# A change to a kernel

A Trainium2 kernel in raw Bass. Each change is traced through the code before it is run; then its result is given, and at the end why.

## The inputs

From the reference program:

~~~python
D_MODEL = 1024
BATCH = 1
SEQ = 256
DEPTH = 2
CHUNK = 64
N_A = DEPTH // 2
N_B = DEPTH - N_A
N_DENSE = (DEPTH + 1) // 2
N_MOE = DEPTH // 2
GMLP_CHUNK = 128
A_FFN = 6 * D_MODEL
A_HALF = A_FFN // 2
A_GROUPS = 8
A_GROUP_DIM = A_HALF // A_GROUPS
B_HEAD_DIM = 64
B_HEADS = D_MODEL // B_HEAD_DIM
Q_BLOCK = 128
D_FF = ((8 * D_MODEL // 3 + 255) // 256) * 256
N_EXPERTS = 8
TOP_K = 2
D_EXPERT = 7 * D_MODEL // 2
RMS_EPS = 1e-6
NEG_INF = -1e30
DEPTH_2 = 1
MIX_WIDTH = D_MODEL
ATT_HEADS = 8
ATT_HEAD_DIM = 64
ATT_W = ATT_HEADS * ATT_HEAD_DIM
ROPE_DIM = ATT_HEAD_DIM // 4
ROPE_THETA = 500000.0
MOBA_BLOCK = 256
MOBA_TOPK = 3
Q_BLOCK_2 = 64
MLSTM_HEADS = 4
MLSTM_QK_DIM = 64
MLSTM_V_DIM = 128
ML_QK_W = MLSTM_HEADS * MLSTM_QK_DIM
ML_V_W = MLSTM_HEADS * MLSTM_V_DIM
MLSTM_CHUNK = 64
D_FF_2 = 4 * D_MODEL
EPS = 1e-6
IN_SPLITS = (ATT_W, ATT_W, ATT_W, ML_QK_W, ML_QK_W, ML_V_W, ML_V_W, MLSTM_HEADS, MLSTM_HEADS)
_drawn_inputs = setup_inputs
def setup_inputs(seed=0):
    out = dict(first_inputs(seed))
    for name, value in second_inputs(seed + 1).items():
        if name != "x":
            out[name + "_2"] = value
    return out
def setup_inputs(seed=0):
    import zlib
    import numpy as np
    out = dict(_drawn_inputs(seed))
    spreads = {}
    factors = {'kv_norm_g': 8.0,
     'kv_b_f': 2.775,
     'k_norm_g': 2.831,
     'b_norm_g': 3.402,
     'q_norm_g': 8.0,
     'b_igate_2': 64.0,
     'g_mlstm_out_2': 66.917,
     'g_mix_post_2': 54.525,
     'g_mlp_pre_2': 55.826,
     'g_mlp_post_2': 84.64,
     'm_norm_g': 4.067}
    for name, (base, spread) in spreads.items():
        noise = np.random.default_rng([zlib.crc32(name.encode()), seed]).standard_normal(out[name].shape)
        drawn = base * np.exp(spread * noise) if base else spread * noise
        out[name] = __import__('jax').numpy.asarray(drawn.astype(out[name].dtype))
    for name, factor in factors.items():
        out[name] = (out[name] * factor).astype(out[name].dtype)
    return out
~~~

## The kernel

This version passes the check below. Parts that the changes do not touch are left out, as marked.

~~~python
from contextlib import ExitStack
import math
import numpy as np
import concourse.bass as bass
from concourse import mybir
ALU = mybir.AluOpType
ACT = mybir.ActivationFunctionType
F32 = mybir.dt.float32
I32 = mybir.dt.int32
U32 = mybir.dt.uint32
F32R = mybir.dt.float32r
AX_X = mybir.AxisListType.X
P = 128
S = 256
NT = S // P
D = 1024
KD = D // P
BANK = 512
SLAB = KD * BANK
SLOTS = 7
EPS = 1e-6
MASKED = -1e30
# ... lines 23 to 31 left out
HEADS = 16
# ... lines 33 to 36 left out
ROW = GA + D
E = 8
D_EXP = 3584
UPS = D_EXP // BANK
DOWNS = D_EXP // (4 * P)
# ... lines 42 to 52 left out
for _p in range(DOWNS - 1):
    ORDER += [("up", _p + 1), ("down", _p)]
ORDER.append(("down", DOWNS - 1))
UP_PARTS, DOWN_PARTS = 4, 2
UNITS_OF = [(kind, s, part) for kind, s in ORDER for part in range(UP_PARTS if kind == "up" else DOWN_PARTS)]
UNIT = SLAB // 2
# ... lines 59 to 65 stand in the diff
TURN_OF = {what: g for g, what in enumerate(TURNS)}
RAW, HIGH = 8, 4
DENSE_FIRST, MOE_AFTER = {}, 97
QKVG = ("K", "Q", "V", "K", "Q", "V", "G", "G")
HEAD_SLABS = tuple(s for s in range(len(QKVG)) if QKVG[s] in "KQ")
STEPS = 2 * HEADS + 3
# ... lines 72 to 76 left out
    at = 16 * s + 4 * q + kk
# ... lines 78 to 132 left out
        self.eng, self.sem, self.n, self.offset = eng, sem, 0, 0
    def then(self, ins):
        ins.then_inc(self.sem, 1)
        self.n += 1
        self.eng.wait_ge(self.sem, self.offset + self.n)
def build(nc, t, out):
    with ExitStack() as ctx:
        def sb(name, shape, dt=F32):
            return ctx.enter_context(nc.sbuf_tensor(name, shape, dt))
        def sem(name):
            return ctx.enter_context(nc.semaphore(name))
        arena_at = -(-nc.sbuf_base // 32) * 32
        ctx.enter_context(nc.sbuf_tensor("arena", [P, SLOTS * SLAB + NT * ROW + 32 * S + KD * S + 8], F32))
        def place(cols, at, name, dt):
# ... lines 147 to 157 left out
        work_all = place(NT * ROW, SLOTS * SLAB, "work_all", F32)
# ... lines 159 to 170 left out
        upto = sb("upto", [P, P])
        ones = sb("ones", [P, P])
        iota = sb("iota", [P, P])
        gains = sb("gains", [P, 74])
        w_forget = sb("w_forget", [P, KD, HEADS])
        w_router = sb("w_router", [P, KD, E])
# ... lines 177 to 180 left out
        routing = sb("routing", [P, 160])
        cum = routing[:, 0:2 * HEADS]
        indices = sb("indices", [P, 2, 8], U32)
        rounds_i = sb("rounds_i", [P, 2], I32)
# ... lines 185 to 190 left out
        G = [ctx.enter_context(nc.psum_tensor(f"G{i}", [P, BANK], F32)) for i in range(4)]
        SM = [ctx.enter_context(nc.psum_tensor(f"SM{i}", [P, BANK], F32)) for i in range(2)]
# ... lines 193 to 196 left out
        xn = xn_all[:, :].rearrange("p (c n) -> p c n", c=NT)
        xT = xT_all[:, :].rearrange("p (k s) -> p k s", s=S)
# ... lines 199 to 216 left out
        ss = stats[:, 0:2]
        rstd = stats[:, 2:4]
# ... lines 219 to 233 left out
        GC = {"a": 0, "f": 8, "kv": 16, "b": 24, "m": 32, "pre2": 40, "mlp2": 48, "mix": 56, "bs": 64, "kq": 72}
# ... lines 235 to 243 left out
        vector_step = sem("vector_step")
        scalar_step = sem("scalar_step")
        gain_rows_ready = sem("gain_rows_ready")
        h_ready = sem("h_ready")
# ... lines 248 to 250 left out
        squares_ready = sem("squares_ready")
        rstd_ready = sem("rstd_ready")
        xn_ready = sem("xn_ready")
        turned = sem("turned")
        turned_copied = [sem("turned_copied_v"), sem("turned_copied_s")]
# ... lines 256 to 263 left out
        small_full = sem("small_full")
        z_ready = sem("z_ready")
        ez_ready = sem("ez_ready")
        ez1_ready = sem("ez1_ready")
        ln_ready = sem("ln_ready")
# ... lines 269 to 275 stand in the diff
        relu_ready = sem("relu_ready")
        relu2_ready = sem("relu2_ready")
        post_squares = sem("post_squares")
# ... lines 279 to 398 left out
        att1, att2 = Attention("att1"), Attention("mix")
# ... lines 400 to 420 left out
        gather_full = sem("gather_full")
        gathered = [sem("gathered_s"), sem("gathered_v")]
# ... lines 423 to 436 left out
        pick = work_all[:, 1280:1536].rearrange("p (c s) -> p c s", c=NT)
        y_lo = work_r[:, 1536:2560]
        e_silu = work_all[:, 2560:3072]
        e_hid = work_all[:, 3072:4096].rearrange("p (b n) -> p b n", b=2)
        e_hT_hi = work_r[:, 4096:5120].rearrange("p (b n) -> p b n", b=2)
        e_hT_lo = work_r[:, 5120:6144].rearrange("p (b n) -> p b n", b=2)
# ... lines 443 to 449 stand in the diff
        rank = routing[:, 64:64 + NT * COLS].rearrange("p (c e) -> p c e", c=NT)
        gate = routing[:, 100:100 + NT * COLS].rearrange("p (c e) -> p c e", c=NT)
        tmp8 = routing[:, 136:144]
        gap = routing[:, 144:146]
        g1 = routing[:, 146:148]
        g2 = routing[:, 148:150]
        total = routing[:, 150:151]
        roundsf = routing[:, 151:152]
# ... lines 458 to 471 left out
        def running_sums(pe, x, n):
            nc.tensor.matmul(SM[1][:, 0:n], upto[:, :], x[:, 0, :], start=True, stop=True)
            nc.tensor.matmul(SM[1][:, n:2 * n], ones[:, :], x[:, 0, :], start=True, stop=False)
            return nc.tensor.matmul(SM[1][:, n:2 * n], upto[:, :], x[:, 1, :], start=False, stop=True)
        v_squared = sem("v_squared")
        gap_diff = sem("gap_diff")
        def log_sigmoid(dve, V, steps, z, w, dst, ez_ready, ez1_ready, ln_ready, logf_ready, n, z_ready):
# ... lines 479 to 482 left out
            V.scalar_tensor_tensor(out=dst, in0=z, scalar=0.0, in1=w, op0=ALU.min, op1=ALU.subtract).then_inc(logf_ready, 1)
# ... lines 484 to 489 left out
        def e_consumed(eng, it, n):
            kind, s, part = UNITS_OF[n]
# ... lines 492 to 505 left out
        def e_make_hi(act, it, n):
            act.wait_ge(e_landed[n % RAW_E // 2], it * (64 * (UNITS // RAW_E)) + 64 * (n // RAW_E + 1))
            if n >= max(HI_ROUNDS):
                e_consumed(act, it, max(m for m in range(n) if HI_PLACE[m % UNITS] == HI_PLACE[n % UNITS]))
            elif n >= LEAD:
                act.wait_ge(down_used, it * (2 * DOWNS - 1))
                act.wait_ge(y_full, it * 2)
            nc.scalar.copy(e_hi_unit(n), e_raw(n, e_arrived)).then_inc(e_hi, 1)
        def e_make_lo(dve, it, n):
            dve.wait_ge(e_hi, it * UNITS + (n + 1))
            nc.vector.tensor_tensor(e_raw(n, e_low), e_raw(n, e_arrived), e_hi_unit(n).bitcast(F32), ALU.subtract
                                    ).then_inc(e_lo, 1)
# ... lines 518 to 534 left out
        def _(sp):
# ... lines 536 to 542 left out
            def load(n):
                ph = phase_of(n)
                u = n - ph.first
                half, s, w = u % 2, u // 2, ph.width
# ... lines 547 to 568 left out
            def fill(e, n):
                kind, s, part = UNITS_OF[n]
# ... lines 571 to 620 left out
        def _(pool):
# ... lines 622 to 639 left out
            for name, src in (("f", t["f_norm_g"][0]), ("kv", t["kv_norm_g"]),
                              ("b", t["b_norm_g"][0]), ("m", t["m_norm_g"][0]), ("pre2", t["g_mix_pre_2"][0]),
                              ("mlp2", t["g_mlp_pre_2"][0])):
                pool.dma_start(row(name, KD), src.rearrange("(k p) -> k p", p=P)).then_inc(gain_rows_landed, 16)
# ... lines 644 to 648 left out
            pool.dma_start(gain_rows[GC["kq"] + 1:GC["kq"] + 2, 0:HD], t["q_norm_g"]).then_inc(gain_rows_landed, 16)
            pool.dma_start(ws_raw, t["a_w_spatial"][0].rearrange("g i j -> i g j")).then_inc(spatial_landed, 16)
            pool.dma_start(w_forget[:, :, :], kv_w[:, :, 2 * D:2 * D + HEADS]).then_inc(small_landed, 16)
# ... lines 652 to 654 left out
            pool.dma_start(b_forget[:, :], t["kv_b_f"].rearrange("(a n) -> a n", a=1).to_broadcast([P, HEADS])
                          ).then_inc(small_landed, 16)
            pool.dma_start(b_if[:, 0:ML_H], t["b_igate_2"].to_broadcast([P, ML_H])).then_inc(small_landed, 16)
            pool.dma_start(b_if[:, ML_H:2 * ML_H], t["b_fgate_2"].to_broadcast([P, ML_H])).then_inc(small_landed, 16)
            pool.dma_start(pos_i[:, :], t["positions_2"][0].rearrange("(c p) -> p c", p=P),
# ... lines 660 to 666 stand in the diff
            pool.wait_ge(rounds_ready, 1)
            rounds = pool.value_load(rounds_i[0:1, 0:1], min_val=1, max_val=2)
            with pool.Fori(0, rounds * E) as it:
                pool.wait_ge(index_ready, it + 1)
                pool.wait_ge(gather_full, it * 2 + 2)
                pool.sem_inc(rows_asked, 1)
                pool.indirect_dma_start(xn[:, 0, :], None, saved_rows, bass.IndirectOffsetOnAxis(token_of[:, :], 0)
                                        ).then_inc(rows_landed, 16)
        @block.scalar
        def _(act):
            steps = Steps(act, scalar_step)
            roots = [0]
            def take_root(w):
                roots[0] += 1
                act.wait_ge(variance_ready, roots[0])
                nc.scalar.activation(root[:, 0:w], variance[:, 0:w], ACT.Sqrt).then_inc(root_ready, 1)
            act.dma_start(gain_rows[0:KD, :], t["a_norm_g"][0].rearrange("(k p) -> k p", p=P)).then_inc(first_rows_landed, 16)
# ... lines 684 to 693 stand in the diff
                    at = slice(c * P, (c + 1) * P)
                    if gc is None:
                        ins = nc.scalar.copy(xT_hi[:, 4 * j:4 * j + 4, at], T[j][:, :].rearrange("p (k s) -> p k s", k=4))
                    else:
                        for k in range(4 * j, 4 * j + 4):
                            ins = nc.scalar.mul(xT_hi[:, k, at], T[j][:, k % 4 * P:(k % 4 + 1) * P], gains[:, gc + k:gc + k + 1])
# ... lines 700 to 707 left out
            def scaled_high(c):
                for j in range(2):
                    act.wait_ge(scaled_ready, 2 * c + j + 1)
                    at = slice(c * P, (c + 1) * P)
                    nc.scalar.copy(xT_hi[:, 4 * j:4 * j + 4, at], x_scaled[:, 4 * j:4 * j + 4, at]).then_inc(split_copied, 1)
# ... lines 713 to 724 left out
            def spatial_copies():
                act.wait_ge(turned, base + 2)
# ... lines 727 to 737 left out
            def gelu_v(s, c):
                act.wait_ge(av.full, 2 * s + c + 1)
                act.wait_ge(rstd_ready, c + 1)
                nc.scalar.activation(work[:, c, s * GDIM:(s + 1) * GDIM], G[2 * (s % 2) + c][:, 0:GDIM], ACT.Gelu,
                                     scale=rstd[:, c:c + 1]).then_inc(av.done, 1)
# ... lines 743 to 800 left out
            def qk_copy(s, c):
                n = 2 * s + c
                what, half = QKVG[s], QKVG[:s].count(QKVG[s])
# ... lines 804 to 816 left out
                else:
                    if s == 6 and c == 0:
                        act.wait_ge(half_rstd_ready, 1)
                    nc.scalar.activation(work[:, c, GA + half * BANK:GA + (half + 1) * BANK], G[c][:, :], ACT.Tanh,
                                         scale=half_rstd[:, c:c + 1]).then_inc(qk.done, 1)
# ... lines 822 to 827 left out
            def step(u):
                w = u - 2
                if 0 <= w < 2 * HEADS:
                    g = TURN_NO[w]
                    act.wait_ge(turned, qk_base + g + 1)
                    if w >= 4:
                        act.wait_ge(att1.out_full, w - 3)
                    nk = P * (w % 2 + 1)
                    nc.scalar.copy(turned_p[:, w % 4, 0:nk], T[g % 2][:, 0:nk]).then_inc(turned_copied[g % 2], 1)
                if u < 2 * HEADS:
                    nk = P * (u % 2 + 1)
                    act.wait_ge(att1.max_ready, u + 1)
                    nc.scalar.activation(p_of(u, nk), G[2 + u % 2][:, 0:nk], ACT.Exp, scale=-1.0,
                                         bias=nmax[:, u:u + 1], accum_out=rowsum[:, u:u + 1]).then_inc(att1.p_ready, 1)
            for s in range(qk.slabs):
                for q in range(4):
                    for kk in range(4):
# ... lines 845 to 856 left out
                        if (s, q, kk) == (0, 2, 3):
                            softplus(act, steps, xn[:, 1, 512:512 + 32], xn[:, 1, 544:544 + 32], z_ready, ez_ready, ez1_ready, ln_ready, 1)
            qk_copy(qk.slabs - 1, 1)
            base = qk_base + len(TURN_NO)
            def gated_high(j):
                act.wait_ge(turned, base + j + 1)
                nc.scalar.copy(hT_hi[:, 2 * j:2 * j + 2, :], T[j % 2][:, :].rearrange("p (k s) -> p k s", k=2)).then_inc(split_copied, 1)
            for j in range(4):
# ... lines 865 to 886 stand in the diff
                if what == "route":
                    ins = nc.scalar.copy(routeT, T[1][:, 0:2 * P])
                else:
# ... lines 890 to 897 stand in the diff
            with act.Fori(0, rounds * E) as it:
                for n in range(0, UNITS, 2):
                    kind, s, part = UNITS_OF[n]
# ... lines 901 to 906 stand in the diff
                        if s == 1:
                            e_turn(it, "route")
                    if kind == "up" and part:
# ... lines 910 to 917 stand in the diff
                    nc.scalar.copy(y_hi[:, b * BANK:(b + 1) * BANK], SM[b][:, :]).then_inc(y_hi_ready, 1)
            base = 0
            norm(12, turned2, base, GC["pre2"])
            act.dma_start(post_gain1, t["g_mix_post_2"].to_broadcast([P, D])).then_inc(post_landed[0], 16)
            base += 4
            pr_base = base
            def pr_copy(s, c):
                act.wait_ge(pr.full, 2 * s + c + 1)
                if s == 0:
                    act.wait_ge(rstd_ready, 8 + c + 1)
                dst = work[:, c, s * BANK:(s + 1) * BANK]
                if s < pr.slabs - 1:
                    nc.scalar.mul(dst, G[c][:, :], rstd[:, c:c + 1]).then_inc(pr.done, 1)
                else:
                    act.wait_ge(half_rstd_ready, 2)
                    nc.scalar.activation(dst, G[c][:, :], ACT.Tanh, scale=half_rstd[:, c:c + 1]).then_inc(pr.done, 1)
            def turn2_copies(at):
                what = TURNS2_AT.get(at - 1, ("",))
                if what[0] == "h":
                    g = TURN2_NO["h", what[2]]
                    act.wait_ge(turned2, pr_base + g + 1)
                    second_head_copy(nc.scalar.copy, nc.scalar.mul, what[2], T[g % 2]).then_inc(turned2_copied[g % 2], 1)
# ... lines 940 to 944 left out
            def step2(u):
                w = u - 2
                if 0 <= w < UNITS2:
                    g, nk = TURN2_NO["p", w], scores2(w)[2]
                    act.wait_ge(turned2, pr_base + g + 1)
                    if w >= 4:
                        act.wait_ge(att2.out_full, w - 3)
# ... lines 952 to 964 left out
                if 2 * ATT_H <= w < UNITS2:
# ... lines 966 to 970 left out
                    nc.scalar.activation(xn[:, 1, m % 4 * ML_V:(m % 4 + 1) * ML_V], work[:, q, 512 + hd * ML_V:512 + (hd + 1) * ML_V], ACT.Square,
                                         accum_out=hss[:, m:m + 1]).then_inc(out_squared, 1)
# ... lines 973 to 995 left out
            def post_norm_squares(full, c):
                for b in (2 * c, 2 * c + 1):
                    act.wait_ge(down_full, full + b + 1)
                    nc.scalar.activation(xn[:, c, (b % 2) * BANK:(b % 2 + 1) * BANK], G[b][:, :], ACT.Square,
                                         accum_out=ss4[:, b:b + 1]).then_inc(post_squares, 1)
# ... lines 1001 to 1037 left out
        def _(pe):
            def turn(tf, tc, g, blocks):
                if not isinstance(g, int) or g >= 2:
                    pe.wait_ge(tc[par(g)], half(g))
                at = 0
                for src in blocks:
                    k = src.shape[-1]
                    ins = nc.tensor.transpose(T[par(g)][0:k, at:at + P], src, ident[:, :])
                    at += P
                ins.then_inc(tf, 1)
            def par(g):
                return g % 2 if isinstance(g, int) else g.par
            def half(g):
# ... lines 1051 to 1224 left out
            def chunk_ready(base, per, tc):
                def ready(k):
# ... lines 1227 to 1230 left out
            def added_turns(ready, base, c):
                tile_turns(tf, tc, base, c, ready)
# ... lines 1233 to 1337 left out
                    pe.wait_ge(tc[k // 2 % 2], (base + k // 2) // 2 + 1)
            att_parts = (lambda k, c: hT_hi[:, k, c * P:(c + 1) * P], lambda k, c: hT_hi[:, HEADS + k, c * P:(c + 1) * P])
# ... lines 1340 to 1363 stand in the diff
                for c in range(NT):
                    ins = nc.tensor.matmul(T[0][:, 0:1], pick[:, c, :], token[:, c:c + 1], start=(c == 0), stop=(c == NT - 1))
                ins.then_inc(index_full, 1)
            def turn_rows(it):
                pe.wait_ge(rows_landed, it * 16 + 16)
                for k in range(KD):
                    ins = nc.tensor.transpose(G[2 + k // 4][:, k % 4 * P:(k % 4 + 1) * P], xn[:, 0, k * P:(k + 1) * P], ident[:, :])
                    if k % 4 == 3:
                        ins.then_inc(gather_full, 1)
# ... lines 1373 to 1378 left out
            def e_turn(it, what):
# ... lines 1380 to 1390 left out
                else:
                    pe.wait_ge(e_turned_lo, it * DOWNS + (0 if g < 2 else 1 if g == 2 else g - 2))
                for n, src in enumerate(blocks):
                    ins = nc.tensor.transpose(T[g % 2][:, n * P:(n + 1) * P], src, ident[:, :])
# ... lines 1395 to 1410 stand in the diff
                        for kk in range(2):
                            k = 2 * part + kk
                            for b in range(2):
                                at = slice((2 * kk + b) * BANK, (2 * kk + b + 1) * BANK)
                                ins = three_products(G[2 * (s % 2) + b][:, :], xg_hi[:, k * P:(k + 1) * P],
                                                     xg_lo[:, k * P:(k + 1) * P], w_hi[:, at], w_lo[:, at], k == 0, k == KD - 1)
# ... lines 1417 to 1432 left out
                    else:
# ... lines 1434 to 1437 left out
                        if part == 0:
                            pe.wait_ge(e_turned_lo, it * DOWNS + (s + 1))
                        final = s == DOWNS - 1 and part == 1
                        pe.wait_ge(e_lo, it * UNITS + (n + 1))
                        for kk in range(2):
                            k = 2 * part + kk
                            for b in range(2):
                                at = slice(kk * D + b * BANK, kk * D + (b + 1) * BANK)
                                ins = three_products(SM[b][:, :], e_hT_hi[:, s % 2, k * P:(k + 1) * P],
# ... lines 1447 to 1449 left out
                                    ins.then_inc(y_full, 1)
                        if not final:
# ... lines 1452 to 1458 stand in the diff
            tf, tc = turned2, turned2_copied
            base = 0
            pe.wait_ge(e_turned_lo, rounds * (E * DOWNS))
            def added_turns2(ready, base, c):
                tile_turns(tf, tc, base, c, ready)
            pr_base = base + 4
            def gate_logits():
# ... lines 1466 to 1468 left out
                ins.then_inc(small_full, 1)
            def gate_sums():
                pe.wait_ge(logf_ready, 2)
                running_sums(pe, xn[:, 1, 576:576 + 8].rearrange("p (c n) -> p c n", c=NT), ML_H).then_inc(small_full, 1)
# ... lines 1473 to 1490 left out
            def step2(u):
                if u < UNITS2:
                    hd, q, nk = scores2(u)
                    bank = G[2 + u % 2]
# ... lines 1495 to 1626 left out
        def _(dve):
# ... lines 1628 to 1631 left out
            def even_turn(tf, tc, g, copy):
                dve.wait_ge(tf, g + 1)
                copy(T[0]).then_inc(tc[0], 1)
# ... lines 1635 to 1655 left out
            def norm_rstd(c):
                squared[0] += 1
                dve.wait_ge(squares_ready, squared[0])
                tile_rstd(c).then_inc(rstd_ready, 1)
                dve.wait_ge(rstd_ready, squared[0])
# ... lines 1661 to 1716 left out
            def add_down(full, c):
                for b in (2 * c, 2 * c + 1):
                    dve.wait_ge(down_full, full + b + 1)
                    dst = h[:, c, (b % 2) * BANK:(b % 2 + 1) * BANK]
                    V.tensor_tensor(dst, dst, G[b][:, :], ALU.add).then_inc(h_ready, 1)
# ... lines 1722 to 1848 left out
                hidden_low(tc, fu.slabs - 1, c, 2)
            base += 2 * fu.slabs
            rest_low(fo)
# ... lines 1852 to 1857 stand in the diff
            sum_parts(tc, base)
            V.tensor_scalar(half_rstd, rstd, 0.5, None, ALU.mult).then_inc(half_rstd_ready, 1)
            heads = lambda c, at: work[:, c, at:at + HEADS * AUG].rearrange("p (h e) -> p h e", e=AUG)
            z = xn[:, 1, 512:544].rearrange("p (c n) -> p c n", c=NT)
# ... lines 1862 to 1865 left out
            def forget():
                dve.wait_ge(small_full, 1)
# ... lines 1868 to 1874 left out
            def head_sums(s, c):
# ... lines 1876 to 1878 left out
                V.tensor_reduce(head_ss[:, p * 16 + 8 * c:p * 16 + 8 * (c + 1)], sq, AX_X, ALU.add).then_inc(head_summed, 1)
# ... lines 1880 to 1884 left out
            def head_norms(p):
# ... lines 1886 to 1897 left out
                which, half = p % 2, p // 2
# ... lines 1899 to 1915 left out
            def step(u):
                if u < 2 * HEADS:
# ... lines 1918 to 1920 left out
                    V.tensor_tensor_reduce(out=G[2 + q][:, 0:nk], in0=G[2 + q][:, 0:nk], in1=causal[:, P * (1 - q):S],
                                           scale=-1.0, scalar=-MASKED, op0=ALU.add, op1=ALU.min,
                                           accum_out=nmax[:, u:u + 1]).then_inc(att1.max_ready, 1)
# ... lines 1924 to 1959 left out
            def gated_low2(j):
                high_parts[0] += 1
                dve.wait_ge(split_copied, high_parts[0])
                V.tensor_tensor(hT_hi[:, HEADS + 2 * j:HEADS + 2 * j + 2, :], T[j % 2][:, :].rearrange("p (k s) -> p k s", k=2),
                                hT_hi[:, 2 * j:2 * j + 2, :].bitcast(F32), ALU.subtract).then_inc(tc[j % 2], 1)
# ... lines 1965 to 1968 left out
            for j in (2, 3):
                gated_low2(j)
# ... lines 1971 to 2030 stand in the diff
                expert_hidden_free(dve, it, p)
# ... lines 2032 to 2040 stand in the diff
            with dve.Fori(0, rounds * E) as it:
                for n in range(0, UNITS, 2):
                    kind, s, part = UNITS_OF[n]
                    if (kind, s, part) == ("up", 4, 0):
                        dve.wait_ge(index_full, it + 1)
                        V.tensor_copy(token_of[:, :], T[0][:, 0:1]).then_inc(index_ready, 1)
                    for ahead in (n + LEAD, n + LEAD + 1):
# ... lines 2048 to 2053 stand in the diff
                            dve.wait_ge(scatter_full, it * 4 + 2 * c + b + 1)
                            dst = h[:, c, b * BANK:(b + 1) * BANK]
                            V.scalar_tensor_tensor(out=dst, in0=SM[b][:, :], scalar=gate[:, c, bass.ds(it, 1)], in1=dst,
                                                   op0=ALU.mult, op1=ALU.add).then_inc(scatter_added, 1)
                    if kind == "up" and part == 0 and s:
                        e_turn(it, s - 1)
                    if kind == "up" and part:
# ... lines 2061 to 2064 left out
                            dve.wait_ge(e_turned, it * len(TURNS))
                        V.tensor_tensor(e_hid[:, s % 2, :], e_silu, G[2 * (s % 2) + 1][:, :], ALU.mult
                                        ).then_inc(up_read, 1)
# ... lines 2068 to 2075 stand in the diff
                    V.tensor_tensor(y_lo[:, at], SM[b][:, :], y_hi[:, at].bitcast(F32), ALU.subtract).then_inc(y_lo_ready, 1)
            def last_added(c):
                for b in range(2):
                    dve.wait_ge(last_scatter, 2 * c + b + 1)
                    dst = h[:, c, b * BANK:(b + 1) * BANK]
                    V.scalar_tensor_tensor(out=dst, in0=(G[2 + b] if c else SM[b])[:, :], scalar=gate[:, c, bass.ds(rounds * E, 1)],
                                           in1=dst, op0=ALU.mult, op1=ALU.add).then_inc(h_ready, 1)
# ... lines 2083 to 2088 left out
            V.tensor_scalar(half_rstd, rstd, 0.5, None, ALU.mult).then_inc(half_rstd_ready, 1)
# ... lines 2090 to 2092 left out
            def gate_sums():
                dve.wait_ge(small_full, 4)
# ... lines 2095 to 2099 left out
            def gate_columns():
                dve.wait_ge(small_full, 5)
# ... lines 2102 to 2137 left out
            def step2(u):
                if u < UNITS2:
# ... lines 2140 to 2142 left out
                    V.tensor_tensor_reduce(out=G[2 + u % 2][:, 0:nk], in0=G[2 + u % 2][:, 0:nk], in1=causal[:, P * (1 - q):S],
                                           scale=-1.0, scalar=-MASKED if m < 0 else minus_bsum[:, m:m + 1], op0=ALU.add, op1=ALU.min,
                                           accum_out=nmax[:, u:u + 1]).then_inc(att2.max_ready, 1)
# ... lines 2146 to 2301 left out
~~~

## The check

Each version is built for the chip and then run in the instruction-level simulator with its race detector on. The run must end, and the outputs must be finite and agree with the reference within bounds. A version can fail by a data race, a semaphore race, a deadlock, NaN or inf, wrong values, a read of memory that it has not written, or a refusal by the build. The simulator fills memory that was never written with NaN and refuses most reads of bytes that still belong to an earlier tile.

## Change 1, to the kernel above

~~~diff
--- before.py
+++ after.py
@@ -59,7 +59,7 @@
 UNITS = len(UNITS_OF)
 RAW_E = 2 * SLOTS
 HI_ROUNDS = [5] * 6 + [4] * 3
-HI_PLACE = [place for r in HI_ROUNDS for place in range(r)]
+HI_PLACE = [(1, 3, 0, 2, 4)[place] for r in HI_ROUNDS for place in range(r)]
 LEAD = 2
 assert UPS == DOWNS and UNITS % RAW_E == 0 and len(HI_PLACE) == UNITS
 TURNS = ["route" if _g == 1 else (_g if _g == 0 else _g - 1) for _g in range(DOWNS + 1)]
@@ -269,7 +269,9 @@
         logf_ready = sem("logf_ready")
         aug_ready = sem("aug_ready")
         gap_exp = sem("gap_exp")
-        mask_ready = sem("mask_ready")
+        sel_ready = sem("sel_ready")
+        ranks_full = sem("ranks_full")
+        row_gains_landed = sem("row_gains_landed")
         rounds_ready = sem("rounds_ready")
         angle_ready = sem("angle_ready")
         sines_ready = sem("sines_ready")
@@ -443,7 +445,9 @@
         xg_hi = work_r[:, 6144:6144 + KD * P]
         xg_lo = work_r[:, 7168:7168 + KD * P]
         COLS = 2 * E + 1
-        logit = routing[:, 0:16].rearrange("p (c e) -> p c e", c=NT)
+        best = routing[:, 0:16].rearrange("p (c e) -> p c e", c=NT)
+        row_gains = xn[:, 1, :]
+        unused = work_all[:, 6144:6144 + D]
         top8 = routing[:, 16:32].rearrange("p (c e) -> p c e", c=NT)
         topi = routing[:, 32:48].rearrange("p (c e) -> p c e", c=NT)
         sel = routing[:, 48:64].rearrange("p (c e) -> p c e", c=NT)
@@ -660,7 +664,9 @@
                           allow_slow_non_contiguous=True).then_inc(small_landed, 16)
             nc.gpsimd.iota(token[:, :], pattern=[[P, NT]], base=0, channel_multiplier=1,
                            allow_small_or_imprecise_dtypes=True).then_inc(token_ready, 1)
-            pool.wait_ge(xn_ready, NT)
+            pool.wait_ge(att1.out_full, 2 * HEADS)
+            pool.dma_start(row_gains, t["m_norm_g"].to_broadcast([P, D])).then_inc(row_gains_landed, 16)
+            pool.wait_ge(xn_ready, 4)
             for c in range(NT):
                 pool.dma_start(saved_rows[c * P:(c + 1) * P, :], xn[:, c, :]).then_inc(rows_saved, 16)
             pool.wait_ge(rows_saved, 16 * NT)
@@ -684,10 +690,10 @@
             def odd_turn(tf, tc, g, copy):
                 act.wait_ge(tf, g + 1)
                 copy(T[1]).then_inc(tc[1], 1)
-            def square(c, ready=None):
+            def square(c, ready=None, junk=None):
                 if ready is not None:
                     act.wait_ge(h_ready, ready)
-                nc.scalar.activation(xn[:, c, :], h[:, c, :], ACT.Square, accum_out=ss[:, c:c + 1]).then_inc(squares_ready, 1)
+                nc.scalar.activation(xn[:, c, :] if junk is None else junk, h[:, c, :], ACT.Square, accum_out=ss[:, c:c + 1]).then_inc(squares_ready, 1)
             def high_turn(tf, g, c, gc):
                 for j in range(2):
                     act.wait_ge(tf, g + j + 1)
@@ -865,22 +871,27 @@
                 gated_high(j)
             base += 4
             rest_high(bo)
+            for n in range(LEAD):
+                e_make_hi(act, 0, n)
+            def router_copy(c):
+                odd_turn(turned, turned_copied, base + 2 * c + 1, lambda bank: nc.scalar.copy(
+                    xT[:, 4:8, c * P:(c + 1) * P], bank[:, :].rearrange("p (k s) -> p k s", k=4)))
+            square(0, 8 + 2, unused)
+            take_root(1)
+            router_copy(0)
+            router_copy(1)
+            square(1, 8 + 4, unused)
+            take_root(1)
+            base += 4
+            act.wait_ge(gap_diff, 1)
+            act.wait_ge(rstd_ready, 8)
             for c in range(NT):
-                square(c, 8 + 2 * c + 2)
-                take_root(1)
-                odd_turn(turned, turned_copied, base + 2 * c + 1, lambda bank: [
-                    nc.scalar.mul(xT[:, k, c * P:(c + 1) * P], bank[:, k % 4 * P:(k % 4 + 1) * P], gains[:, GC["m"] + k:GC["m"] + k + 1])
-                    for k in range(4, 8)][-1])
-            base += 4
-            act.wait_ge(gap_diff, 2)
-            nc.scalar.activation(gap, gap, ACT.Exp).then_inc(gap_exp, 1)
+                ins = nc.scalar.activation(gap[:, c:c + 1], gap[:, c:c + 1], ACT.Exp, scale=rstd[:, c:c + 1])
+            ins.then_inc(gap_exp, 1)
             def gather_copy(it):
                 for half in range(2):
                     act.wait_ge(gather_full, it * 2 + (half + 1))
-                    for k in range(4 * half, 4 * half + 4):
-                        ins = nc.scalar.mul(xg_hi[:, k * P:(k + 1) * P], G[2 + half][:, (k % 4) * P:(k % 4 + 1) * P],
-                                            gains[:, GC["m"] + k:GC["m"] + k + 1])
-                ins.then_inc(gathered[0], 1)
+                    nc.scalar.copy(xg_hi[:, half * BANK:(half + 1) * BANK], G[2 + half][:, :]).then_inc(gathered[0], 1)
             def e_turn(it, what):
                 g = TURN_OF[what]
                 act.wait_ge(e_turned, it * len(TURNS) + g + 1)
@@ -890,8 +901,6 @@
                     expert_hidden_free(act, it, what)
                     ins = nc.scalar.copy(e_hT_hi[:, what % 2, :], T[g % 2][:, :])
                 ins.then_inc(e_turned_hi, 1)
-            for n in range(LEAD):
-                e_make_hi(act, 0, n)
             gather_copy(0)
             act.wait_ge(rounds_ready, 1)
             rounds = act.value_load(rounds_i[0:1, 0:1], min_val=1, max_val=2)
@@ -901,6 +910,7 @@
                     for ahead in (n + LEAD, n + LEAD + 1):
                         e_make_hi(act, it, ahead)
                         if (kind, s, ahead) == ("down", DOWNS - 2, n + LEAD):
+                            gather_copy(it + 1)
                             e_turn(it, DOWNS - 1)
                     if kind == "up" and part == 0 and s:
                         e_turn(it, s - 1)
@@ -910,8 +920,6 @@
                         act.wait_ge(up_full, it * UPS + s + 1)
                         act.wait_ge(up_read, it * UPS + s + 2)
                         nc.scalar.activation(e_silu, G[2 * (s % 2)][:, :], ACT.Silu).then_inc(e_silu_ready, 1)
-                    if kind == "down" and s == DOWNS - 2:
-                        gather_copy(it + 1)
                 act.wait_ge(scatter_full, it * 4 + 4)
                 for b in range(2):
                     act.wait_ge(y_full, it * 2 + b + 1)
@@ -1340,24 +1348,33 @@
             after = base + 4
             split_down(bo, *att_parts, att_ready, other=lambda: added_turns(8, after, 0))
             base = after
-            for c in range(NT):
-                if c:
-                    added_turns(8, base, c)
+            def router(c):
                 for j in range(2):
                     pe.wait_ge(tc[j], base // 2 + c + 1)
                 chunks(SM[c][:, 0:E], xT, c, w_router, E).then_inc(logits_full, 1)
+            def later_turn(j):
+                pe.wait_ge(h_ready, 8 + 2 + j + 1)
+                turn(tf, tc, base + 2 + j, [h[:, 1, k * P:(k + 1) * P] for k in range(4 * j, 4 * j + 4)])
+            later_turn(0)
+            router(0)
+            later_turn(1)
+            router(1)
             base += 4
-            pe.wait_ge(mask_ready, 1)
-            running_sums(pe, sel, E)
-            nc.tensor.matmul(SM[1][:, 2 * E:3 * E], ones[:, :], sel[:, 0, :], start=True, stop=False)
-            nc.tensor.matmul(SM[1][:, 2 * E:3 * E], ones[:, :], sel[:, 1, :], start=False, stop=True).then_inc(small_full, 1)
-            def gather(it):
-                for k in range(KD):
+            pe.wait_ge(sel_ready, 1)
+            nc.tensor.matmul(G[0][:, 0:E], upto[:, :], sel[:, 0, :], start=True, stop=True)
+            nc.tensor.matmul(G[0][:, E:2 * E], ones[:, :], sel[:, 0, :], start=True, stop=False)
+            pe.wait_ge(sel_ready, 2)
+            nc.tensor.matmul(G[0][:, E:2 * E], upto[:, :], sel[:, 1, :], start=False, stop=True).then_inc(ranks_full, 1)
+            nc.tensor.matmul(G[0][:, 2 * E:3 * E], ones[:, :], sel[:, 0, :], start=True, stop=False)
+            nc.tensor.matmul(G[0][:, 2 * E:3 * E], ones[:, :], sel[:, 1, :], start=False, stop=True).then_inc(small_full, 1)
+            def gather():
+                for half in range(2):
                     for c in range(NT):
-                        ins = nc.tensor.matmul(G[2 + k // 4][:, (k % 4) * P:(k % 4 + 1) * P], xn[:, c, k * P:(k + 1) * P],
-                                               pick[:, c, :], start=(c == 0), stop=(c == NT - 1))
-                    if k % 4 == 3:
-                        ins.then_inc(gather_full, 1)
+                        pe.wait_ge(xn_ready, half + 1 if c == 0 else half + 3)
+                        for k in range(4 * half, 4 * half + 4):
+                            ins = nc.tensor.matmul(G[2 + half][:, k % 4 * P:(k % 4 + 1) * P], xn[:, c, k * P:(k + 1) * P],
+                                                   pick[:, c, :], start=(c == 0), stop=(c == NT - 1))
+                    ins.then_inc(gather_full, 1)
             def next_tokens(it):
                 pe.wait_ge(pick_ready, it + 2)
                 pe.wait_ge(e_turned_lo, it * DOWNS + 2)
@@ -1395,16 +1412,15 @@
                 ins.then_inc(e_turned, 1)
             pe.wait_ge(token_ready, 1)
             pe.wait_ge(pick_ready, 1)
-            pe.wait_ge(xn_ready, NT)
-            gather(0)
+            gather()
             pe.wait_ge(rounds_ready, 1)
             rounds = pe.value_load(rounds_i[0:1, 0:1], min_val=1, max_val=2)
             with pe.Fori(0, rounds * E) as it:
-                for q in range(2):
-                    pe.wait_ge(gathered[q], it + 1)
                 for n, (kind, s, part) in enumerate(UNITS_OF):
                     w_hi, w_lo = e_hi_unit(n), e_raw(n, e_low)
                     if kind == "up":
+                        if s == 0 and part % 2 == 0:
+                            pe.wait_ge(gathered[1], it * 2 + (part // 2 + 1))
                         if part == 0:
                             pe.wait_ge(up_read, it * UPS + s + 1)
                         pe.wait_ge(e_lo, it * UNITS + (n + 1))
@@ -1452,7 +1468,7 @@
                             ins.then_inc(down_used, 1)
             for b in range(2):
                 pe.wait_ge(y_lo_ready, rounds * (2 * E) + 2)
-                pe.wait_ge(gathered[b], rounds * E + 1)
+                pe.wait_ge(gathered[b], rounds * (2 * E) + 2)
             pe.wait_ge(e_turned_hi, rounds * (E * len(TURNS)))
             scatter(0, last_scatter, SM)
             scatter(1, last_scatter, G[2:4])
@@ -1852,6 +1868,8 @@
             dve.wait_ge(small_landed, 16 * 7)
             V.tensor_tensor(w_forget[:, :, :], w_forget[:, :, :],
                             gains[:, GC["kv"]:GC["kv"] + KD].rearrange("p (k n) -> p k n", n=1).to_broadcast([P, KD, HEADS]), ALU.mult)
+            V.tensor_tensor(w_router[:, :, :], w_router[:, :, :],
+                            gains[:, GC["m"]:GC["m"] + KD].rearrange("p (k n) -> p k n", n=1).to_broadcast([P, KD, E]), ALU.mult)
             norm(tc, None, lambda c: add_down(4, c), after=qk)
             base += 4
             qk_base = base
@@ -1971,60 +1989,55 @@
             base += 4
             rest_low(bo)
             for c in range(NT):
-                add_down(8, c)
-                norm_rstd(c)
-                even_turn(tf, tc, base + 2 * c, lambda bank: [
-                    V.tensor_scalar(xT[:, k, c * P:(c + 1) * P], bank[:, k * P:(k + 1) * P], gains[:, GC["m"] + k:GC["m"] + k + 1],
-                                    None, ALU.mult) for k in range(4)][-1])
-            base += 4
-            for c in range(NT):
                 steps.then(V.memset(rank[:, c, 2 * E:COLS], -1000.0))
+            V.memset(gate[:, :, 0:1], 0.0)
             V.memset(y_hi.bitcast(F32), 0.0)
             V.memset(y_lo.bitcast(F32), 0.0).then_inc(y_lo_ready, 1)
             V.memset(routeT.bitcast(F32), 0.0).then_inc(y_lo_ready, 1)
-            for c in range(NT):
+            for n in range(LEAD):
+                e_make_lo(dve, 0, n)
+            def router_copy(c):
+                even_turn(tf, tc, base + 2 * c, lambda bank: V.tensor_copy(
+                    xT[:, 0:4, c * P:(c + 1) * P], bank[:, :].rearrange("p (k s) -> p k s", k=4)))
+            def normed(c, half):
+                at = slice(half * BANK, (half + 1) * BANK)
+                V.scalar_tensor_tensor(out=xn[:, c, at], in0=h[:, c, at], scalar=rstd[:, c:c + 1], in1=row_gains[:, at],
+                                       op0=ALU.mult, op1=ALU.mult).then_inc(xn_ready, 1)
+            def choose(c):
                 dve.wait_ge(logits_full, c + 1)
-                steps.then(V.tensor_scalar(logit[:, c, :], SM[c][:, 0:E], rstd[:, c:c + 1], None, ALU.mult))
-                steps.then(V.max(top8[:, c, :], logit[:, c, :]))
-                steps.then(V.max_index(indices[:, c, :], top8[:, c, :], logit[:, c, :]))
+                logit = SM[c][:, 0:E]
+                steps.then(V.max(top8[:, c, :], logit))
+                steps.then(V.max_index(indices[:, c, :], top8[:, c, :], logit))
                 steps.then(V.tensor_copy(topi[:, c, :], indices[:, c, :]))
-                V.tensor_tensor(gap[:, c:c + 1], top8[:, c, 1:2], top8[:, c, 0:1], ALU.subtract).then_inc(gap_diff, 1)
-            for c in range(NT):
-                V.tensor_scalar(xn[:, c, :], h[:, c, :], rstd[:, c:c + 1], None, ALU.mult).then_inc(xn_ready, 1)
-            dve.wait_ge(gap_exp, 1)
-            steps.then(V.tensor_scalar(g1, gap, 1.0, None, ALU.add))
-            steps.then(V.reciprocal(g1, g1))
-            steps.then(V.tensor_tensor(g2, gap, g1, ALU.mult))
-            for c in range(NT):
-                steps.then(V.tensor_scalar(sel[:, c, :], iota[:, 0:E], topi[:, c, 0:1], None, ALU.is_equal))
-                steps.then(V.tensor_scalar(tmp8, iota[:, 0:E], topi[:, c, 1:2], None, ALU.is_equal))
-                steps.then(V.tensor_scalar(gate[:, c, 1:E + 1], sel[:, c, :], g1[:, c:c + 1], None, ALU.mult))
-                steps.then(V.scalar_tensor_tensor(out=gate[:, c, 1:E + 1], in0=tmp8, scalar=g2[:, c:c + 1], in1=gate[:, c, 1:E + 1],
-                                                  op0=ALU.mult, op1=ALU.add))
-                steps.then(V.tensor_tensor(sel[:, c, :], sel[:, c, :], tmp8, ALU.add))
-                steps.then(V.tensor_copy(gate[:, c, E + 1:2 * E + 1], gate[:, c, 1:E + 1]))
-            V.memset(gate[:, :, 0:1], 0.0).then_inc(mask_ready, 1)
-            dve.wait_ge(small_full, 3)
-            for c in range(NT):
-                steps.then(V.tensor_tensor(rank[:, c, 0:E], sel[:, c, :], SM[1][:, c * E:(c + 1) * E], ALU.mult))
-                steps.then(V.tensor_scalar(rank[:, c, 0:E], rank[:, c, 0:E], -1.0, None, ALU.add))
-                steps.then(V.tensor_scalar(rank[:, c, E:2 * E], rank[:, c, 0:E], float(-P), None, ALU.add))
-            steps.then(V.tensor_reduce(total, SM[1][:, 2 * E:3 * E], AX_X, ALU.max))
-            steps.then(V.tensor_scalar(roundsf, total, float(P), 1.0, ALU.is_gt, ALU.add))
-            steps.then(V.tensor_copy(rounds_i[:, 0:1], roundsf))
-            steps.then(V.tensor_scalar(roundsf, roundsf, float(E), -1.0, ALU.mult, ALU.add))
-            V.tensor_copy(rounds_i[:, 1:2], roundsf).then_inc(rounds_ready, 1)
+                steps.then(V.tensor_scalar(best[:, c, :], iota[:, 0:E], topi[:, c, 0:1], None, ALU.is_equal))
+                V.scalar_tensor_tensor(out=sel[:, c, :], in0=iota[:, 0:E], scalar=topi[:, c, 1:2], in1=best[:, c, :],
+                                       op0=ALU.is_equal, op1=ALU.add).then_inc(sel_ready, 1)
+            add_down(8, 0)
+            norm_rstd(0)
+            router_copy(0)
+            dve.wait_ge(row_gains_landed, 16)
+            normed(0, 0)
+            add_down(8, 1)
+            router_copy(1)
+            base += 4
+            choose(0)
+            normed(0, 1)
+            choose(1)
+            norm_rstd(1)
+            V.tensor_tensor(gap, top8[:, :, 1], top8[:, :, 0], ALU.subtract).then_inc(gap_diff, 1)
+            dve.wait_ge(sel_ready, 2)
+            dve.wait_ge(ranks_full, 1)
+            steps.then(V.tensor_tensor(rank[:, :, 0:E], sel, G[0][:, 0:2 * E].rearrange("p (c e) -> p c e", c=NT), ALU.mult))
             def make_pick(it):
                 for c in range(NT):
-                    ins = V.tensor_scalar(pick[:, c, :], iota[:, :], rank[:, c, bass.ds(it, 1)], None, ALU.is_equal)
+                    ins = V.tensor_scalar(pick[:, c, :], iota[:, :], 1.0, rank[:, c, bass.ds(it, 1)], ALU.add, ALU.is_equal)
                 ins.then_inc(pick_ready, 1)
             def gather_copy(it):
-                dve.wait_ge(gathered[0], it + 1)
-                for k in range(KD):
-                    ins = V.scalar_tensor_tensor(out=xg_lo[:, k * P:(k + 1) * P], in0=G[2 + k // 4][:, (k % 4) * P:(k % 4 + 1) * P],
-                                                 scalar=gains[:, GC["m"] + k:GC["m"] + k + 1],
-                                                 in1=xg_hi[:, k * P:(k + 1) * P].bitcast(F32), op0=ALU.mult, op1=ALU.subtract)
-                ins.then_inc(gathered[1], 1)
+                for half in range(2):
+                    dve.wait_ge(gathered[0], it * 2 + (half + 1))
+                    at = slice(half * BANK, (half + 1) * BANK)
+                    V.tensor_tensor(xg_lo[:, at], G[2 + half][:, :], xg_hi[:, at].bitcast(F32), ALU.subtract
+                                    ).then_inc(gathered[1], 1)
             def e_turn(it, p):
                 g = TURN_OF[p]
                 dve.wait_ge(e_turned_hi, it * len(TURNS) + g + 1)
@@ -2032,9 +2045,26 @@
                 V.tensor_tensor(e_hT_lo[:, p % 2, :], T[g % 2][:, :], e_hT_hi[:, p % 2, :].bitcast(F32), ALU.subtract
                                 ).then_inc(e_turned_lo, 1)
             make_pick(0)
-            for n in range(LEAD):
-                e_make_lo(dve, 0, n)
+            for half in range(2):
+                normed(1, half)
+            dve.wait_ge(small_full, 3)
+            steps.then(V.tensor_reduce(total, G[0][:, 2 * E:3 * E], AX_X, ALU.max))
+            steps.then(V.tensor_scalar(roundsf, total, float(P), 1.0, ALU.is_gt, ALU.add))
+            steps.then(V.tensor_copy(rounds_i[:, 0:1], roundsf))
+            steps.then(V.tensor_scalar(roundsf, roundsf, float(E), -1.0, ALU.mult, ALU.add))
+            V.tensor_copy(rounds_i[:, 1:2], roundsf).then_inc(rounds_ready, 1)
             gather_copy(0)
+            steps.then(V.tensor_scalar(rank[:, :, E:2 * E], rank[:, :, 0:E], float(-P), None, ALU.add))
+            dve.wait_ge(gap_exp, 1)
+            steps.then(V.tensor_scalar(g1, gap, 1.0, None, ALU.add))
+            steps.then(V.reciprocal(g1, g1))
+            steps.then(V.tensor_tensor(g2, gap, g1, ALU.mult))
+            steps.then(V.tensor_tensor(g1, g1, g2, ALU.subtract))
+            for c in range(NT):
+                steps.then(V.tensor_scalar(best[:, c, :], best[:, c, :], g1[:, c:c + 1], None, ALU.mult))
+                steps.then(V.scalar_tensor_tensor(out=gate[:, c, 1:E + 1], in0=sel[:, c, :], scalar=g2[:, c:c + 1], in1=best[:, c, :],
+                                                  op0=ALU.mult, op1=ALU.add))
+            steps.then(V.tensor_copy(gate[:, :, E + 1:2 * E + 1], gate[:, :, 1:E + 1]))
             dve.wait_ge(rounds_ready, 1)
             rounds = dve.value_load(rounds_i[0:1, 0:1], min_val=1, max_val=2)
             V.memset(tmp8, 0.0).then_inc(up_read, 2)
@@ -2048,6 +2078,7 @@
                         e_make_lo(dve, it, ahead)
                         if (kind, s, ahead) == ("down", DOWNS - 2, n + LEAD):
                             e_turn(it, DOWNS - 1)
+                            gather_copy(it + 1)
                     if kind == "up" and s == 0:
                         c = part // 2
                         for b in range(2):
@@ -2068,8 +2099,6 @@
                         if s == 2:
                             dve.wait_ge(e_turned, it * len(TURNS) + TURN_OF["route"] + 1)
                             make_pick(it + 1)
-                    if kind == "down" and s == DOWNS - 2:
-                        gather_copy(it + 1)
                 for b in range(2):
                     dve.wait_ge(y_hi_ready, it * 2 + b + 1)
                     at = slice(b * BANK, (b + 1) * BANK)
~~~

### Trace

1. The hunks in diff order.
- `HI_PLACE`: permutes the high-part places within each round.
- Semaphores: `mask_ready` goes; `sel_ready`, `ranks_full` and `row_gains_landed` come.
- Views: `best` replaces `logit`, `row_gains = xn[:, 1, :]`, `unused` is work columns 6144:7168.
- Pool: waits `att1.out_full`, loads `m_norm_g` into `row_gains`, then waits `xn_ready` 4.
- Scalar: `square` takes a junk target. `e_make_hi` moves earlier, router copies lose the gain, Exp takes `scale=rstd`, and `gather_copy` counts per half and moves.
- PE: `router` and `later_turn`, rank sums in `G[0]`, `gather` reordered to half, c, k, `gathered` waits per half.
- Vector: the gain is folded into `w_router`; `normed` and `choose` are new; rank, gate and rounds are reordered; `pick` compares iota + 1.

2. `HI_PLACE`. A round of 5 gives 1,3,0,2,4 and a round of 4 gives 1,3,0,2. Each is a set without repeats, and a round of 4 uses only 0..3, as before. Length stays 6*5 + 3*4 = 42 = UNITS. `e_make_hi` searches the last m with the same place, so its wait follows the permutation. The lines that map a place to columns are left out.

3. Semaphore `xn_ready`. Vector issues `normed(0,0)`, `normed(0,1)`, `normed(1,0)`, `normed(1,1)`, giving 1 to 4. PE waits `half + 1 if c == 0 else half + 3`: 1, 3 for half 0 and 2, 4 for half 1. Each names the right writer, and Pool waits 4 before saving both rows.

4. Are the row gains destroyed before use? They lie in `xn[:, 1, :]`. `normed(0,0)` follows `dve.wait_ge(row_gains_landed, 16)`, and both c = 0 calls precede those for c = 1 on the Vector queue. `normed(1, half)` reads and overwrites the same columns element by element. Squares go to `unused`, so Scalar does not overwrite the gains. That suspicion closes.

5. Can the router stage deadlock? Vector adds tile 0 (`h_ready` 10); Scalar squares and roots it; Vector gets rstd and copies the first turn. `add_down(8, 1)` gives 11 and 12, which `later_turn(0)` and `later_turn(1)` await. Scalar does both router copies before `square(1, 12, unused)`, and Vector reaches `norm_rstd(1)` only after `choose(1)`. PE needs only `T` copies for `router(1)`. No cycle appears.

6. Routing values. Positive rstd does not change the order of logits, so unscaled logits give the same top 2, and Exp gets the gap times rstd after `rstd_ready` 8. With g1 = 1/(1+e), g2 = e/(1+e): `best*(g1-g2) + sel*g2` is g1 for the first choice and g2 for the second. Rank r, unshifted, matches iota + 1 = r; an unselected 0 matches nothing, and after -128 it is still outside 1..128. The padding -1000 never matches. The arithmetic holds.

7. `G[0]` for rank sums. Its earlier down result is read by `add_down(8, 0)` before `choose(0)`, whose last instruction meets `sel_ready` 1. Columns 0:8 are complete before the start on 8:16; the group on 8:16 finishes before 16:24 starts, so no open group is cleared. However, `ranks_full` is raised before two more matmuls into the same bank, while Vector may read `G[0][:, 0:2 * E]`. Nothing orders that read with those two matmuls. The bytes are disjoint, yet the Trainium skill's PSUM page says that engines must be kept apart by bank and quadrant. This is a possible collision: the two matmuls are eight columns wide and already queued behind the incrementing one.

8. `gather`, run by hand for half = 0 in bank `G[2]`. The new nest is c outside, k inside:
- c=0, k=0: `start=(c == 0)` is true, `stop` false, columns 0:128.
- c=0, k=1: start true, columns 128:256.
- c=0, k=2: start true, columns 256:384.
- c=0, k=3: start true, columns 384:512.
- c=1, k=0..3: start false, same columns.
Are four groups open at once in one 2 KiB bank? Yes: 4*128*4 = 2048 bytes, all 128 partitions. The removed nest closed each k with its c=1 matmul before the next start.

9. The Trainium skill (PSUM page) states that a first matmul clears the written bits of the whole bank in the quadrants it writes, and a later non-first matmul overwrites where the bit is clear. After k=3 of c=0 only columns 384:512 have the bit. Then c=1, k=0 finds clear bits at 0:128 and overwrites; k=1 and k=2 do the same. Only k=3 adds. For half 1 in `G[3]`, k=4, 5, 6 are lost and k=7 adds.

10. Does that loss reach an output? `pick[:, 0, :]` selects tokens 0..127 for expert 0. Its rows lose 6 of 8 chunks, becoming zeros from the c=1 product, which is finite. `gather_copy(0)` splits exactly this into `xg_hi` and `xg_lo` for iteration 0, and the result scatters into `h` with expert 0's gate. Later iterations use `turn_rows` from `saved_rows` and are right. Nothing recomputes iteration 0. About a quarter of 128 tokens would be affected under even routing.

11. Handoffs of the gather. `gathered[0]` rises 2 per gather and Vector waits `it*2 + half + 1`. `gathered[1]` matches at parts 0 and 2 of slab 0, where k starts at 0 and 4. After R iterations the last counts are 2R + 2, as the tail waits for. Scalar and Vector both move the next copy to the ahead branch of the down slab `DOWNS - 2`, in opposite order to their `e_turn`. Vector's `e_turn(DOWNS - 1)` needs Scalar's, which needs PE's turn and `expert_hidden_free` and stands behind Scalar's copy; Scalar's copy needs `gather_full`, whose loop placement is left out. No cycle is shown.

12. Weighing. By the page's bit rule, the lost partial sums of step 9 occur on every schedule and leave finite wrong numbers. The bank overlap of step 7 is the rival: it comes earlier in the program but depends on timing or on how strictly the detector treats disjoint bytes of one bank. The forecast is wrong values, from expert 0's gathered rows.

Verdict before the run: it gives wrong values (chance of passing: 6 in 100).

### Result

The version failed with a data race.

~~~text
PsumBankConflict: PSUM bank conflict (core 0): DVE READ(G0) and the earlier PE WRITE(G0) both use PSUM bank 0, partitions 0-31, and nothing orders them: the earlier instruction is PE instruction #2742 and engine DVE is only synchronized with PE instructions through #2740.
Prior Instruction I-6980 :  PE Matmult out=[dt.float32@G0_set+16:[[512, 128], [1, 8]]] in=[dt.float32@routing_set+56:[[160, 128], [1, 8]], dt.float32@ones_set:[[128, 128], [1, 128]]] start_tensor_calc=False stop_tensor_calc=True tile_size=(128, 128) tile_position=(0, 0)  update:S[small_full]++1
Current Instruction I-10827 : DVE TensorTensor wait:S[ranks_full]>=1 out=[dt.float32@routing_set+64:[[160, 128], [17, 2], [1, 8]]] in=[dt.float32@routing_set+48:[[160, 128], [1, 16]], dt.float32@G0_set:[[512, 128], [1, 16]]] op=AluOpType.mult  update:S[vector_step]++1
~~~

## Trying a fix

Step 7 found the reported fault: `ranks_full` rises at PE #2740, while #2742, which raises `small_full`, still writes `G[0]` columns 16:24 as the DVE product reads bank 0. The totals need another bank; `SM[1]` is free after `sel_ready` 2. Steps 8 and 9 found a second slip, in `gather`, mended by one `start` per bank.

~~~diff
--- before.py
+++ after.py
@@ -1366,6 +1366,6 @@
             pe.wait_ge(sel_ready, 2)
             nc.tensor.matmul(G[0][:, E:2 * E], upto[:, :], sel[:, 1, :], start=False, stop=True).then_inc(ranks_full, 1)
-            nc.tensor.matmul(G[0][:, 2 * E:3 * E], ones[:, :], sel[:, 0, :], start=True, stop=False)
-            nc.tensor.matmul(G[0][:, 2 * E:3 * E], ones[:, :], sel[:, 1, :], start=False, stop=True).then_inc(small_full, 1)
+            nc.tensor.matmul(SM[1][:, 2 * E:3 * E], ones[:, :], sel[:, 0, :], start=True, stop=False)
+            nc.tensor.matmul(SM[1][:, 2 * E:3 * E], ones[:, :], sel[:, 1, :], start=False, stop=True).then_inc(small_full, 1)
             def gather():
                 for half in range(2):
@@ -1374,5 +1374,5 @@
                         for k in range(4 * half, 4 * half + 4):
                             ins = nc.tensor.matmul(G[2 + half][:, k % 4 * P:(k % 4 + 1) * P], xn[:, c, k * P:(k + 1) * P],
-                                                   pick[:, c, :], start=(c == 0), stop=(c == NT - 1))
+                                                   pick[:, c, :], start=(c == 0 and k == 4 * half), stop=(c == NT - 1))
                     ins.then_inc(gather_full, 1)
             def next_tokens(it):
@@ -2049,5 +2049,5 @@
                 normed(1, half)
             dve.wait_ge(small_full, 3)
-            steps.then(V.tensor_reduce(total, G[0][:, 2 * E:3 * E], AX_X, ALU.max))
+            steps.then(V.tensor_reduce(total, SM[1][:, 2 * E:3 * E], AX_X, ALU.max))
             steps.then(V.tensor_scalar(roundsf, total, float(P), 1.0, ALU.is_gt, ALU.add))
             steps.then(V.tensor_copy(rounds_i[:, 0:1], roundsf))
~~~

The rank read in `G[0]` now has no PE write behind `ranks_full`. `SM[1]` was last read in `choose(1)`, before `sel_ready` 2, and its totals are read before `rounds_ready`, which PE awaits. In `gather` one clear per bank lets c = 0 overwrite and c = 1 add. The risks are a simulator objection to groups without their own start, and a stall around the moved `gather_copy`, whose PE side is left out. Chance of passing: 77 in 100.

The patched version stopped with an error in the simulator.

~~~text
RuntimeError: I-6990: start=False matmul into G2 outside an open accumulation group in that PSUM bank (none started, already stopped, or the data belongs to another group): missing start=True?
~~~

### A second try, on top of the first

The first fault is gone: the run passed the `ranks_full` read and stopped at PE I-6990 in `gather`. There the first patch fell short, because the simulator refuses a `start=False` product outside an open accumulation group in that PSUM bank. With `start=(c == 0 and k == 4 * half)`, the c = 0, k = 0 product opens a group on `G[2]` columns 0:128, and the next one, k = 1, writes columns 128:256 without a start. The change's nest, c outside and k inside, is the line at fault: it needs four groups open in one bank, which neither a start for each nor one start for all can serve here. A repair has to close each group before the next opens. Putting k outside and c inside does so, and the waits on `xn_ready` for each half and tile stay.

~~~diff
--- before.py
+++ after.py
@@ -1370,9 +1370,9 @@
             def gather():
                 for half in range(2):
-                    for c in range(NT):
-                        pe.wait_ge(xn_ready, half + 1 if c == 0 else half + 3)
-                        for k in range(4 * half, 4 * half + 4):
+                    for k in range(4 * half, 4 * half + 4):
+                        for c in range(NT):
+                            pe.wait_ge(xn_ready, half + 1 if c == 0 else half + 3)
                             ins = nc.tensor.matmul(G[2 + half][:, k % 4 * P:(k % 4 + 1) * P], xn[:, c, k * P:(k + 1) * P],
-                                                   pick[:, c, :], start=(c == 0 and k == 4 * half), stop=(c == NT - 1))
+                                                   pick[:, c, :], start=(c == 0), stop=(c == NT - 1))
                     ins.then_inc(gather_full, 1)
             def next_tokens(it):
~~~

Each 128-column group is now opened by c = 0 and closed by c = 1 before the next start, as in the kernel before the change, so both tiles add up and the simulator's rule holds. The last product of a half still raises `gather_full`, so its count stays 2 per gather. The patch adds only repeated waits. What remains is a fault further on, in the moved `gather_copy` or the tail, whose neighbours are left out. Chance of passing: 86 in 100.

The patched version passed the check.

The run confirms totals in `SM[1]` and the closed groups of `gather` together (not run on a chip); neither was run without a change to the other place. It cures both faults. "The totals need another bank" is too strong: raising `ranks_full` only on the last of the `G[0]` products would also order the read, which was not run. The patch gives up early c = 0 products for the last three k of each half, so "adds only repeated waits" is false. "nor one start for all can serve" is unproven: counted from I-6980, I-6990 is likely c = 1, k = 1, after the `stop` of c = 1, k = 0. So "A repair has to close each group before the next opens" is unproven too.

## Why change 1 failed

The deciding rule is the Trainium skill's, on its PSUM page: engines are kept apart by bank and quadrant, not by address. The old kernel raised `small_full` on its last `SM[1]` matmul, and Vector read only after 3.

On a chip the same page says an overlap raises `PSUM_COLLISION` and can corrupt the read. The hazard is real; whether these two short matmuls would still run when the read starts was not run.

`gather` broke a second rule of that page: a starting product clears the written bits of its whole bank. The old nest closed each k first.

The trace in hindsight. Step 7 found the exact pair, but called it "a possible collision", and step 12 ranked it below wrong values because it "depends on timing or on how strictly the detector treats disjoint bytes". That was assumed. The rule it cited is per bank and quadrant, and the check asks whether anything orders the accesses; no wait does, so no schedule excuses it.

The order was also printed. PE enters `gather()` proper only after `pick_ready` 1, and Vector raises that in `make_pick(0)`, after the read of `G[0]`. The fault of steps 8 to 10 therefore comes later on every schedule.

That second fault follows from the skill page's bit rule, but the change's own starts were never run past the first fault, so whether the simulator would give wrong values or refuse the products is not shown. The refusal in the first try concerned a different set of starts. The patched version lacks the fault, since each k is closed before the next start. The recounts in steps 2, 3 and 11 hold, and so does step 5.

To carry over. When a semaphore is raised before the last matmul into a PSUM bank, check whether another engine's read or write released by it leaves the later matmuls into the same bank and quadrant unordered, disjoint columns included. Rank such a fault by where the waits place it against any other fault found. When a loop nest over matmuls is turned round, recount which `start` and which `stop` falls between the products of each bank.
